# A change to a kernel

A Trainium2 kernel in raw Bass. Each change is traced through the code before it is run; then its result is given, and at the end why.

## The inputs

From the reference program:

~~~python
D_MODEL = 1024
BATCH = 1
SEQ = 256
DEPTH = 1
D_MIX = D_MODEL
HEAD_DIM = 64
G_WIDTH = D_MIX // 4
R_WIDTH = 3 * D_MIX // 8
M_WIDTH = D_MIX - G_WIDTH - R_WIDTH
G_HEADS = G_WIDTH // HEAD_DIM
R_HEADS = R_WIDTH // HEAD_DIM
M_HEADS = M_WIDTH // HEAD_DIM
CHUNK = 128
W_LORA = 64
A_LORA = 64
G_LORA = 128
CONV_K = 3
G_PROJ = 2 * G_WIDTH
R_PROJ = 3 * R_WIDTH + W_LORA + A_LORA + G_LORA
M_PROJ = 4 * M_WIDTH + 4 * M_HEADS
P_IN = G_PROJ + R_PROJ + M_PROJ
N_EXPERTS = 32
TOP_K = 4
D_FF = D_MODEL
SWIGLU_LIMIT = 7.0
SWIGLU_ALPHA = 1.702
MOE_BLOCK = 256
LN_EPS = 1e-5
RWKV_GN_EPS = 64e-5
DEEPNORM_ALPHA = (2 * DEPTH) ** 0.25
DEEPNORM_BETA = (8 * DEPTH) ** -0.25
kernel_name = 'hybrid_gmlp_rwkv7_mlstm_moe_encoder'
~~~

The reference program's inputs, by name, type and shape:

~~~text
x: float32 [1, 256, 1024]
w_in: float32 [1, 1024, 3480]
gmlp_ln_g: float32 [1, 256]
gmlp_ln_b: float32 [1, 256]
gmlp_ws: float32 [1, 4, 128, 128]
gmlp_bs: float32 [1, 4, 128]
rwkv_mu: float32 [1, 2, 1408]
rwkv_w0: float32 [1, 2, 384]
rwkv_w2: float32 [1, 2, 64, 384]
rwkv_a0: float32 [1, 2, 384]
rwkv_a2: float32 [1, 2, 64, 384]
rwkv_g2: float32 [1, 128, 384]
rwkv_k_k: float32 [1, 384]
rwkv_k_a: float32 [1, 384]
rwkv_r_k: float32 [1, 6, 64]
rwkv_ln_g: float32 [1, 384]
rwkv_ln_b: float32 [1, 384]
mlstm_conv_w: float32 [1, 3, 768]
mlstm_conv_b: float32 [1, 768]
mlstm_gate_b: float32 [1, 24]
mlstm_ln_g: float32 [1, 384]
w_out: float32 [1, 1024, 1024]
ln1_g: float32 [1, 1024]
ln1_b: float32 [1, 1024]
router_w: float32 [1, 1024, 32]
router_b: float32 [1, 32]
exp_w1: float32 [1, 32, 1024, 2048]
exp_b1: float32 [1, 32, 2048]
exp_w2: float32 [1, 32, 1024, 1024]
exp_b2: float32 [1, 32, 1024]
ln2_g: float32 [1, 1024]
ln2_b: float32 [1, 1024]
~~~

## The kernel

This version passes the check below. Parts that the changes do not touch are left out, as marked.

~~~python
import numpy as np
import concourse.bass as bass
from concourse import mybir
from contextlib import ExitStack
P = 128
D = 1024
S = 256
KD = D // P
NCH = S // P
HD = 64
RH = 6
RW = RH * HD
NP = RH // 2
GW = 256
NE = 32
# ... lines 16 to 18 left out
NBUF = 10
ROUNDS = 3
LOADS = 19
FIXED_E = 25
MAXPASS = S // SLOTS
F = 1024
# ... lines 25 to 51 left out
        before = (row < col) if d == 0 else (row > col)
# ... lines 53 to 71 left out
T_TILES = ([("C", 0, "v", 2), ("C", 128, "wa", 0), ("C", 256, "gd", 0)]
           + [("A", 128 * i, "rk"[i // 3], i % 3) for i in range(4)]
           + [("B", 0, "k", 1), ("B", 128, "k", 2), ("B", 256, "v", 0), ("B", 384, "v", 1)]
           + [("D", 128 * i, "m", i) for i in range(4)] + [("E", 0, "m", 4), ("E", 128, "m", 5)])
# ... lines 76 to 78 left out
PIECES = {"C": (R0 + 1024, 384, 2), "A": (R0, 512, 3), "B": (R0 + 512, 512, 4), "D": (M0, 512, 5),
          "E": (M0 + 512, 256, 0), "F": (M0 + 768, 384, 1), "G": (M0 + 1152, 408, 0), "H": (0, 512, 1)}
OUT_ORDER = ((0, 1), (5, 6), (2, 3), (7, 4))
TOK_TILES = [(p, c) for p in "FGH" for c in range(NCH)]
def encoder_kernel(nc, t, out, dbg=None):
# ... lines 84 to 89 left out
    with ctx:
        def sem(name):
            return ctx.enter_context(nc.semaphore(name))
# ... lines 93 to 96 left out
        bank = [ctx.enter_context(nc.psum_tensor(f"bank{i}", [P, 512], f32)) for i in range(8)]
        npass_i = ctx.enter_context(nc.sbuf_tensor("npass_i", [P, 1], i32))
        top = [0]
        def carve(n):
            o = top[0]
            top[0] += n
            assert top[0] <= POOLN, top[0]
            return o
        def view(o, *shape):
            n = int(np.prod(shape))
            a = pool_t[:, o:o + n]
            names = "abcd"[:len(shape)]
            if len(shape) == 1:
                return a
            return a.rearrange(f"p ({' '.join(names)}) -> p {' '.join(names)}",
                               **{k: v for k, v in zip(names[1:], shape[1:])})
# ... lines 113 to 131 left out
        x_tok = view(carve(2048), NCH, D)
        o_xT = carve(2048)
        xT = view(o_xT, KD, S)
        o_grp = carve(2048)
        grp = view(o_grp, NCH, D)
# ... lines 137 to 161 left out
        top[0] = o_even + SLOT + KD * NE + NE + 2 * KD - NP * S
# ... lines 163 to 219 left out
            kt_.append(rview(4, o + 1024, 2, NCH, P))
            bt_.append(rview(4, o + 1536, 2, NCH, P))
        ar_.append(view(o_si, 2, NCH, 2, P))
        kt_.append(rview(3, 1536, 2, NCH, P))
        bt_.append(rview(3, 2560, 2, NCH, P))
# ... lines 225 to 237 stand in the diff
        mlg = view(carve(NCH * NE), NCH, NE)
        mcum = view(carve(NCH * NE), NCH, NE)
        msk = view(carve(NCH * NE), NCH, NE)
        gates = view(carve(NCH * NE), NCH, NE)
        al_id = view(carve(P), P)
        o_fixed = o_even + SLOT
        assert top[0] <= o_fixed + 4 * D
        top[0] = o_fixed + 5 * D
        fixed_w1 = view(o_fixed, 2, 2 * F)
        fixed_w2 = view(o_fixed + 4 * D, 1, D)
        posm = view(carve(NCH * (NE * MAXPASS + 1)), NCH, NE * MAXPASS + 1)
        gatex = view(carve(NCH * (NE * MAXPASS + 1)), NCH, NE * MAXPASS + 1)
        small = view(carve(32), 32)
        bias = view(carve(F), F)
# ... lines 252 to 254 left out
        esel = view(carve(SLOTS), SLOTS)
        all_gT = (kst[:, C_ONES:C_ONES + P], hot[:, 0:P])
        gsel = view(carve(NCH * P), NCH, P)
        o_xs = carve(512)
        xs = view(o_xs, 4, P)
# ... lines 260 to 270 stand in the diff
        BUF = ((False, o_even), (True, 4), (True, 5), (True, 2), (True, 3), (False, POOLN - SLOT), (False, o_cst),
               (True, 0), (True, 1), (False, o_xT))
        def buffer(b, *shape):
            in_ring, o = BUF[b]
            return rview(o, 0, *shape) if in_ring else view(o, *shape)
        w1b = [buffer(b, 2, 2 * F) for b in range(NBUF)]
        w2b = [buffer(b, 4, D) for b in range(NBUF)]
        lne = buffer(5, 2, 2, D)[:, 0]
# ... lines 279 to 281 left out
        stream = [r for r in read_order if r != (FIXED_E, 0)]
        nth = {r: n for n, r in enumerate(stream)}
        assert len(stream) == NBUF * LOADS + 1
# ... lines 285 to 330 left out
        s_piece = {p: sem(f"w_in_{p}_loaded") for p in PIECES}
        s_wout = sem("w_out_loaded")
        s_late = sem("x_and_ln1_rows_loaded")
        s_rw = sem("router_weights_loaded")
        s_rws = sem("router_gain_sums_ready")
# ... lines 336 to 342 stand in the diff
        s_lora = sem("lora_inputs_ready")
        s_z = sem("z_done")
        s_sig = sem("z_sigmoid_done")
        s_vtr = sem("v_transposed")
        s_vev = sem("vtok_evacuated")
# ... lines 348 to 401 left out
        s_x1e = sem("residual_sumT_evacuated")
        s_lg = sem("logits_done")
        s_rexp_in = sem("router_exp_ready")
        s_rexp = sem("router_exp_done")
        s_msk = sem("expert_mask_ready")
# ... lines 407 to 413 stand in the diff
        s_gts = sem("gate_selection_transposed")
        s_gtev = sem("gate_selection_evacuated")
        s_w1 = sem("w1_piece_used")
        s_w1h = sem("first_rows_of_piece_used")
        s_gsum = sem("gate_half_summed")
# ... lines 419 to 421 left out
        s_w2 = sem("w2_piece_used")
        s_yev = sem("expert_out_evacuated")
# ... lines 424 to 426 left out
        s_fin = sem("x2_half_ready")
        s_cen = sem("last_half_centred")
        s_finp = sem("last_x2_half_ready")
        s_row = [sem(f"row_load{j}_landed") for j in range(5)]
# ... lines 431 to 436 left out
        s_gtr2 = sem("tokens_transposed")
        s_htr = sem("hidden_transposed")
        s_htev = sem("hiddenT_evacuated")
        s_hm = sem("up_half_clipped_or_gate_half_done")
# ... lines 441 to 446 left out
        s_spr = sem("ln2_rows_spread")
        s_spe = sem("ln2_second_halves_copied")
# ... lines 449 to 452 left out
        s_al = sem("scaled_identity_and_epsilon_ready")
# ... lines 454 to 456 left out
        s_ach = sem("act_step")
        s_pch = sem("pool_step")
        w_out = t["w_out"][0].rearrange("(k p) n -> p k n", p=P)
        ew1 = t["exp_w1"][0].rearrange("e (q p j) n -> e q p j n", p=P, j=2)
# ... lines 461 to 469 left out
        def _(sp):
            def load_piece(p):
                _, n, slot = PIECES[p]
                sp.dma_start(rview(slot, 0, KD * n), t["w_in_" + p]).then_inc(s_piece[p], 16)
            x_T = t["x_T"].rearrange("p (k s) -> p k s", k=KD)
            sp.dma_start(xT[:, 0:4], x_T[:, 0:4]).then_inc(s_xT[0], 16)
            _, n, slot = PIECES["C"]
            sp.dma_start(rview(slot, 0, KD * P), t["w_in_C"][:, 0:KD * P]).then_inc(s_first, 16)
            sp.dma_start(xT[:, 4:8], x_T[:, 4:8]).then_inc(s_xT[1], 16)
            sp.dma_start(rview(slot, KD * P, KD * (n - P)), t["w_in_C"][:, KD * P:]).then_inc(s_piece["C"], 16)
# ... lines 480 to 484 left out
            load_piece("F")
# ... lines 486 to 494 left out
            def load(n, e, q):
                src, dst = (ew1[e][q], w1b[n % NBUF]) if q < 4 else (ew2[e][q - 4], w2b[n % NBUF])
                sp.dma_start(dst, src).then_inc(s_buf[n % NBUF], 16)
            def used(it, q):
                if q < 4:
                    sp.wait_ge(s_w1, it * 4 + q + 1)
                else:
                    sp.wait_ge(s_w2, it * 2 + q - 3)
            def weight_stream(it0, half0):
                e, q = stream[NBUF]
                sp.wait_ge(s_w1h, half0)
                sp.dma_start(w2b[0][:, 0:2], ew2[e][q - 4][:, 0:2]).then_inc(s_row[0], 16)
                used(it0, 0)
                sp.dma_start(w2b[0][:, 2:4], ew2[e][q - 4][:, 2:4]).then_inc(s_buf[0], 16)
                for n in range(NBUF + 1, NBUF + 4):
                    used(it0, n - NBUF)
                    load(n, *stream[n])
                e, q = stream[NBUF + 4]
                sp.wait_ge(s_w1h, half0 + 1)
                sp.dma_start(w1b[4][:, 0], ew1[e][q][:, 0]).then_inc(s_row[1], 16)
                used(it0, 4)
                sp.dma_start(w1b[4][:, 1], ew1[e][q][:, 1]).then_inc(s_buf[4], 16)
                first = NBUF + 5
                per, rounds = 6 * GROUP, (6 * FIXED_E - first) // (6 * GROUP)
                with sp.Fori(0, rounds) as g:
                    for j in range(5, per + 5):
                        used(it0 + g * GROUP + j // 6, j % 6)
                        load(NBUF + j, g * GROUP + (NBUF + j) // 6, (NBUF + j) % 6)
                for n in range(first + per * rounds, len(stream)):
                    e, q = stream[n - NBUF]
# ... lines 525 to 530 stand in the diff
                    if (e, q) in parts:
                        for signal, r0, r1 in parts[e, q]:
                            sp.dma_start(w2b[n % NBUF][:, r0:r1], ew2[e][q - 4][:, r0:r1]).then_inc(signal, 16)
                    else:
                        load(n, e, q)
            sp.wait_ge(s_ops, NP)
            load(0, 0, 0)
# ... lines 538 to 543 left out
            load(1, 0, 1)
            sp.wait_ge(s_arg, RH)
            load(2, 0, 2)
            sp.wait_ge(s_o, NP)
            load(3, 0, 3)
            sp.wait_ge(s_ot, NP)
            load(4, 0, 4)
            sp.wait_ge(s_grp, 7)
            sp.dma_start(lnr, ln_rows[:, 0:2]).then_inc(s_late, 16)
            for g in range(2):
                sp.dma_start(bias[NE * g:NE * g + NE], t["exp_b1"][0][:, F * g:F * g + F]).then_inc(s_bias, 16)
            for g in (2, 3):
                sp.dma_start(bias[NE * g:NE * g + NE], t["exp_b2"][0]).then_inc(s_bias, 16)
            load(5, 0, 5)
            load(6, 1, 0)
            sp.dma_start(fixed_w2, ew2[FIXED_E][1][:, 3:4]).then_inc(s_fixed, 16)
            for h in range(2):
                sp.wait_ge(s_mix, 3 + h)
# ... lines 562 to 570 stand in the diff
            sp.dma_start(fixed_w1[:, 1:2], ew1[FIXED_E][0][:, 1:2]).then_inc(s_fixed, 16)
            weight_stream(0, 1)
            npass = sp.value_load(npass_i[0:1, 0:1], min_val=1, max_val=MAXPASS)
            with sp.If(npass > 1):
                with sp.Fori(1, npass) as p:
                    sp.wait_ge(s_w2, p * (2 * NE))
                    for n in range(NBUF):
                        load(n, *stream[n])
                    weight_stream(p * NE, p * (2 * FIXED_E // GROUP) + 1)
            for n in range(4):
                if n < 3:
                    sp.wait_ge(s_fin, n + 1)
# ... lines 583 to 588 left out
        def _(act):
            A = nc.scalar.activation
            roots = [0]
            achain = [2]
# ... lines 593 to 595 left out
            for dst, o in ((lora2.rearrange("p d c -> p (d c)"), 0), (g2, 2 * RW), (wsT.rearrange("p g q -> p (g q)"), 3 * RW)):
                act.dma_start(dst, t["small_weights"][:, o:o + dst.shape[1]]).then_inc(s_small, 16)
            def base_of(i):
# ... lines 599 to 602 left out
                if i < NR:
                    if i == 0:
                        act.wait_ge(s_par, 16)
                        act.wait_ge(s_own, 1)
                    m = MU_COL[kind] + (j if kind in "rkv" else 0)
                    A(base[:, i % 2], bank[i % 4][:, 0:S], ACT.Copy, scale=own[:, m:m + 1]).then_inc(s_base, 1)
                else:
                    A(base[:, i % 2], bank[i % 4][:, 0:S], ACT.Identity, bias=par("cb", j),
                      scale=par("cw", 6 + j)).then_inc(s_base, 1)
# ... lines 612 to 637 left out
            A(kk, kk, ACT.Ln).then_inc(s_ach, 1)
            act.wait_ge(s_ach, 1)
            A(kk, kk, ACT.Exp, scale=-0.5).then_inc(s_kkd, 1)
            act.wait_ge(s_vtr, 1)
            A(vtok[:, 0], bank[4][:, 0:RW], ACT.Copy)
            A(vtok[:, 1], bank[5][:, 0:RW], ACT.Copy).then_inc(s_vev, 1)
# ... lines 644 to 646 left out
            A(gate_r[:, 0], bank[6][:, 0:RW], ACT.Copy)
            A(gate_r[:, 1], bank[7][:, 0:RW], ACT.Copy).then_inc(s_vev, 1)
            def inv_root(which):
# ... lines 650 to 652 left out
                A(v, v, ACT.Ln).then_inc(s_ach, 1)
                achain[0] += 1
                act.wait_ge(s_ach, achain[0])
                A(v, v, ACT.Exp, scale=-0.5).then_inc(s_std, 1)
            def key_scales(pt):
# ... lines 658 to 660 left out
                A(b["rrk"], rT[:, pt], ACT.Copy, scale=par("rk", pt))
                A(b["kka"], kT[:, pt], ACT.Copy, scale=par("ka", pt)).then_inc(s_ksc, 1)
            def decay_exps(pt):
                b = prep_[pt]
                act.wait_ge(s_rel, pt + 1)
                A(b["inv"], b["srel"], ACT.Exp, scale=KAPPA)
                A(b["inc"], b["srel"], ACT.Exp, scale=-KAPPA)
                A(gam[:, pt], gam[:, pt], ACT.Exp, scale=-KAPPA)
                A(b["exc"], b["exc"], ACT.Exp, scale=-KAPPA).then_inc(s_exp, 1)
            def token_values(j):
                act.wait_ge(s_proj, NT + j + 1)
                A(mv[:, j, :, 0:HD], bank[(NT + j) % 4][:, 0:RW].rearrange("p (h e) -> p h e", h=RH),
                  ACT.Copy).then_inc(s_base, 1)
            def out_gates(j):
# ... lines 675 to 677 left out
                A(gt[:, j - 2], b[:, RW:RW + 24], ACT.Copy).then_inc(s_base, 1)
# ... lines 679 to 697 left out
            A(row1[0:6], row1[0:6], ACT.Exp, scale=-1.0).then_inc(s_ach, 1)
            act.wait_ge(s_ach, 2)
# ... lines 700 to 712 left out
            def factors(h):
                act.wait_ge(s_arg, h + 1)
                A(ebuf, ebuf, ACT.Exp, scale=-1.0).then_inc(s_de, 1)
            def turned_in(pt, n, d):
                act.wait_ge(s_xn, 2 * NL * pt + 2 * n + d + 1)
                y = pview(1 + 4 * d, 0, 4, P)
                if n < NL - 1:
                    A(by_late(ym[:, d], d, n + 1), split(y, d, n + 1), ACT.Copy).then_inc(s_xup, 1)
                else:
                    A(ym[:, d], y, ACT.Copy).then_inc(s_xup, 1)
            def identities():
                for d in range(2):
                    A(ym[:, d], ident.unsqueeze(1).broadcast_to([P, 4, P]), ACT.Copy).then_inc(s_yid, 1)
            act.wait_ge(s_ops, NP - 1)
            identities()
            for pt in range(NP):
                for n in range(1, NL):
# ... lines 730 to 732 left out
                    for d in range(2):
                        act.wait_ge(s_tt, 12 * pt + 2 * n + d - 1)
                        A(tT[:, d], pview(4 * d + 2, 0, 2, P), ACT.Copy).then_inc(s_tev, 1)
                        if n == 2:
                            A(bktok[:, d], pview(4 * d + 2, 256, 2, P), ACT.Copy).then_inc(s_bkev, 1)
                    if n == 3:
                        if pt == 0:
                            act.wait_ge(s_gcol, 1)
                            A(emt, emt, ACT.Exp, scale=-1.0).then_inc(s_gcev, 1)
# ... lines 742 to 750 left out
                for step in range(2):
                    for d in range(2):
                        c = d if step == 0 else 1 - d
                        act.wait_ge(s_w, 4 * pt + 2 * step + d + 1)
                        A(wbuf[:, d, c::2], pview(4 * d, 0, 2, HD), ACT.Copy).then_inc(s_wev, 1)
                    if step == 0:
                        factors(2 * pt + 1)
                    for d in range(2):
                        c = d if step == 0 else 1 - d
                        act.wait_ge(s_u, 4 * pt + 2 * step + d + 1)
                        A(ubuf[:, d, c::2], pview(4 * d + 2, 256, 4, HD)[:, c::2], ACT.Copy).then_inc(s_uev, 1)
                    if step == 0:
                        for d in range(2):
                            act.wait_ge(s_h, 2 * pt + d + 1)
                            for h in range(2):
                                hp = slice(HD * h, HD * h + HD)
                                last = A(hst[hp, d, hp], bank[4 * d][hp, 0:HD], ACT.Copy, scale=gam[hp, pt, d:d + 1])
                            last.then_inc(s_hev, 1)
                act.wait_ge(s_o, pt + 1)
                A(oT, pview(3, 0, NCH, P), ACT.Copy).then_inc(s_oTe, 1)
                if pt < NP - 1:
                    identities()
            for g in range(3):
                act.wait_ge(s_gT, g + 1)
                A(xT[:, 2 * g:2 * g + 2, :], pview(g, 0, 2, S), ACT.Copy).then_inc(s_gTe, 1)
# ... lines 776 to 778 left out
            A(xT[:, 6:8, :], pview(3, 0, 2, S), ACT.Copy).then_inc(s_gTe, 1)
            def wide_root(n):
                act.wait_ge(s_var2, n)
                v = mvar[:, (n - 1) % 2, 1:2]
                achain[0] += 1
                A(v, v, ACT.Ln).then_inc(s_ach, 1)
                act.wait_ge(s_ach, achain[0])
                A(v, v, ACT.Exp, scale=-0.5).then_inc(s_std2, 1)
            def turned_back(n):
                act.wait_ge(s_x1t, n + 1)
                c, q = n // 2, n % 2
                A(xT[:, 4 * q:4 * q + 4, P * c:P * c + P], pview(n, 0, 4, P), ACT.Copy).then_inc(s_x1e, 1)
# ... lines 791 to 794 left out
            for c in range(NCH):
                act.wait_ge(s_rexp_in, c + 1)
                last = A(gates[:, c], lg[:, c], ACT.Exp, bias=small[:, c:c + 1])
            last.then_inc(s_rexp, 1)
            nc.scalar.preload_act_table_set("sigmoid_and_others")
            act.wait_ge(s_moe, 1)
# ... lines 801 to 808 stand in the diff
                A(gT, bank[b][:, 0:S], ACT.Copy).then_inc(s_gtev, 1)
            def all_gates_turned(p):
                act.wait_ge(s_gpt, p + 1)
# ... lines 812 to 830 stand in the diff
                tokens(p * NE)
# ... lines 832 to 867 stand in the diff
            act.wait_ge(s_ach, achain[0])
# ... lines 869 to 875 stand in the diff
            mm = nc.tensor.matmul
            tr = nc.tensor.transpose
            loaded = []
            def piece_ready(p):
                if p not in loaded:
                    pe.wait_ge(s_piece[p], 16)
                    loaded.append(p)
# ... lines 883 to 888 left out
            def t_tile(i):
# ... lines 890 to 896 left out
                w = rview(PIECES[p][2], KD * col, KD, P)
                for k in range(KD):
                    if i == 0 and k == 4:
                        pe.wait_ge(s_xT[1], 16)
                    last = mm(bank[i % 4][:, 0:S], w[:, k], xT[:, k], start=(k == 0), stop=(k == KD - 1))
                last.then_inc(s_proj, 1)
            def tok_tile(j):
# ... lines 904 to 907 left out
                w = rview(PIECES[p][2], 0, KD, n)
                for k in range(KD):
                    last = mm(bank[(NT + j) % 4][:, 0:n], xT[:, k, P * c:P * c + P], w[:, k, :],
                              start=(k == 0), stop=(k == KD - 1))
# ... lines 912 to 1166 left out
            def out_proj(c, hf, ks):
                for k in ks:
                    last = mm(bank[4 + 2 * c + hf][:, :], xT[:, k, P * c:P * c + P],
                              wout[hf][:, OUT_ORDER[k // 2][k % 2]], start=(k == 0), stop=(k == KD - 1))
                if k == KD - 1:
# ... lines 1172 to 1175 left out
                    last = tr(pview(n, 0, 4, P)[:, k], x_tok[:, c, P * (4 * q + k):P * (4 * q + k + 1)], ident)
                last.then_inc(s_x1t, 1)
            def logits(c, q):
                pe.wait_ge(s_x1e, 2 * c + q + 1)
                for k in range(4 * q, 4 * q + 4):
                    last = mm(bank[4 + c][:, 0:NE], xT[:, k, P * c:P * c + P], rwg[:, 0, k], start=(k == 0),
# ... lines 1182 to 1190 stand in the diff
            weigh(2 * NP - 1)
            scans_turned(NP - 1, 6)
            for g in range(3):
                turn_group(g)
            pe.wait_ge(s_gTe, 3)
            for hf in range(2):
# ... lines 1197 to 1204 left out
            out_proj(1, 0, range(2, KD))
# ... lines 1206 to 1211 left out
            logits(0, 1)
            out_proj(1, 1, (4, 5))
            pe.wait_ge(s_y, 3)
            pe.wait_ge(s_rwr, 1)
            turn_sum(2)
            out_proj(1, 1, (6, 7))
# ... lines 1218 to 1223 stand in the diff
            pe.wait_ge(s_msk, 1)
# ... lines 1225 to 1232 stand in the diff
            def gather_rows():
                for c in range(NCH):
                    for hf in range(2):
                        last = mm(bank[7][SLOTS * hf:SLOTS * hf + SLOTS, :], sel[:, c], x_tok[:, c, 512 * hf:512 * hf + 512],
                                  start=(c == 0), stop=(c == NCH - 1))
                last.then_inc(s_gath, 1)
            def gather_turn(n):
                pe.wait_ge(s_xsr, n)
                for j in range(4):
                    o = 256 * (j // 2) + j % 2
                    last = tr(pview(6, 0, 4, P)[:, j], xsr[:, o:o + 255:2], ident)
                last.then_inc(s_gtr2, 1)
            def combine(c, stop, done=None, last_to=None):
                for hf in range(2):
                    hp = slice(SLOTS * hf, SLOTS * hf + SLOTS)
                    last = mm(bank[2 * c + hf][:, :], gT[hp, P * c:P * c + P], ysb[hp, :], start=False, stop=stop,
                              skip_group_check=True)
                    if done is not None:
                        last.then_inc(done, 1)
                if last_to is not None:
                    last.then_inc(last_to, 1)
            def bias_rows(kinds, stop=False):
                for g in kinds:
                    gp = slice(NE * g, NE * g + NE)
                    for hf in range(2):
# ... lines 1258 to 1264 stand in the diff
                    for n, (g, k) in enumerate(order):
                        lhs = xs[:, k % 4, SLOTS * (k // 4):SLOTS * (k // 4) + SLOTS]
                        for hf in range(2):
                            hp = slice(SLOTS * hf, SLOTS * hf + SLOTS)
                            o = F * g + 512 * hf
                            last = mm(bank[4 + g][hp, :], lhs, row(k % 2)[:, o:o + 512], start=False,
                                      stop=(k == KD - 1), skip_group_check=(k < 2))
                        if q == 0 and n == 1 and half_used:
                            last.then_inc(s_w1h, 1)
# ... lines 1274 to 1284 stand in the diff
                              hidden[:, k % 4, SLOTS * (k // 4):SLOTS * (k // 4) + SLOTS],
                              w[:, 512 * hf:512 * hf + 512], start=(k == 0), stop=(k == KD - 1))
                return last
            def second_layer_half(h, loaded, hidden, b, half_used=False, rest=None):
# ... lines 1289 to 1295 stand in the diff
                last.then_inc(s_w2, 1)
            def gather_next(it):
                pe.wait_ge(s_sel, it + 1)
                gather_rows()
            def turn_gates(it, b):
                pe.wait_ge(s_gsel, it + 1)
                for c in range(NCH):
                    last = tr(bank[b][:, P * c:P * c + P], gsel[:, c], ident)
                last.then_inc(s_gts, 1)
# ... lines 1305 to 1309 left out
            def next_biases(it):
                pe.wait_ge(s_esel, it + 2)
                pe.wait_ge(s_hm, it * 2 + 1)
                bias_rows((0, 1)).then_inc(s_esu, 1)
# ... lines 1314 to 1319 left out
            def all_out_biases():
                for c in range(NCH):
                    for hf in range(2):
                        gp = slice(NE * (2 + hf), NE * (3 + hf))
                        mm(bank[2 * c + hf][:, :], all_gT[c][gp], bias[gp, 512 * hf:512 * hf + 512], start=False, stop=False,
                           skip_group_check=True)
# ... lines 1326 to 1334 stand in the diff
                    if (e, q) == (FIXED_E, 5):
                        return lambda j: w2b[n % NBUF][:, j] if j < 3 else fixed_w2[:, 0]
                    return lambda j: (w1b if q < 4 else w2b)[n % NBUF][:, j]
# ... lines 1338 to 1348 stand in the diff
                gather_turn(it + 2)
# ... lines 1350 to 1372 stand in the diff
                    w2_row(j, xs, 5, row(j))
                pe.wait_ge(s_yev, a + 2)
                combine(0, False)
                combine(1, False, last_to=s_comb)
                pe.wait_ge(s_row[2], p * 16 + 16)
                for j in range(2, 4):
                    last = w2_row(j, xs, 5, row(j))
                last.then_inc(s_w2, 1)
                w = w2b[nth[NE - 1, 5] % NBUF]
                for i, rows in ((0, (0, 1)), (3, (2,)), (4, (3,))):
                    pe.wait_ge(s_row[i], p * 16 + 16 if i else p * 32 + 32)
                    for j in rows:
                        last = w2_row(4 + j, xs, 5, w[:, j])
                last.then_inc(s_w2, 1)
                pe.wait_ge(s_gtev, b + 1)
            residual(1)
            pe.wait_ge(s_bias, 64)
            pe.wait_ge(s_moe, 1)
# ... lines 1391 to 1399 stand in the diff
                with pe.Fori(0, FIXED_E // GROUP) as g:
                    for m in range(GROUP):
                        expert(p * NE + g * GROUP + m, pieces_of(None, m, base + g * (16 * ROUNDS), p * 32 + 16), p, m == 0)
                for e in range(FIXED_E // GROUP * GROUP, NE - 2):
                    expert(p * NE + e, pieces_of(e, e, base), p, False)
# ... lines 1405 to 1410 stand in the diff
            for half in range(2):
                for j in range(4):
                    for i in (2 * half, 2 * half + 1):
                        r = slice(32 * i, 32 * i + 4)
                        one_row = ident[r, 32 * i + j:32 * i + j + 1].broadcast_to([4, P])
                        last = mm(bank[4 + i][:, P * j:P * j + P], one_row, lnraw[r], start=True, stop=True, skip_group_check=True)
                last.then_inc(s_spr, 1)
        @block.gpsimd
        def _(pool):
# ... lines 1420 to 1458 left out
            nc.gpsimd.memset(ysb, 0.0).then_inc(s_yev, 1)
            pool.wait_ge(s_pos, 1)
            rows4 = t["ln_rows"][0, 2 * D:4 * D].rearrange("(a q n) -> a q n", a=4, q=4)
# ... lines 1462 to 1464 left out
            pool.wait_ge(s_spe, 2)
            pool.wait_ge(s_cen, 1)
            step(nc.gpsimd.tensor_tensor(xe, xe, lne[:, 0, 512:1024], ALU.mult))
            pool.wait_ge(s_spe, 3)
            nc.gpsimd.tensor_tensor(xe, xe, lne[:, 1, 512:1024], ALU.add).then_inc(s_finp, 1)
        @block.vector
        def _(dve):
# ... lines 1472 to 1499 left out
            V.tensor_scalar(own, own, 1.0, None, ALU.add).then_inc(s_own, 1)
            def shifted(i):
# ... lines 1502 to 1504 left out
                if i < NR:
                    m = MU_COL[kind] + (j if kind in "rkv" else 0)
                    prev, nxt = par("mu0", m), par("mu1", m)
                    dst = {"r": rT, "k": kT, "v": vT}[kind][:, j] if kind in "rkv" else {"wa": wa, "gd": gd}[kind]
                else:
                    prev, nxt = par("cw", j), par("cw", 12 + j)
                    dst = qk[:, j]
                link(V.scalar_tensor_tensor(b[:, 1:S], src[:, 0:S - 1], prev, b[:, 1:S], ALU.mult, ALU.add))
                V.scalar_tensor_tensor(dst[:, 0:S - 1], src[:, 1:S], nxt, b[:, 0:S - 1], ALU.mult, ALU.add)
                V.tensor_copy(dst[:, S - 1:S], b[:, S - 1:S]).then_inc(s_shift, 1)
# ... lines 1515 to 1639 left out
            def divide(h):
# ... lines 1641 to 1646 left out
                link(V.reciprocal(rec, den))
# ... lines 1648 to 1773 left out
            V.tensor_scalar(al_id, ident, ALPHA, None, ALU.mult).then_inc(s_al, 1)
            V.memset(small[:, 20:21], LN_EPS).then_inc(s_al, 1)
# ... lines 1776 to 1789 left out
            def centred(c):
                link(V.bn_aggr(mvar[:, c], bns[:, c].rearrange("p a b -> p (a b)")))
                V.tensor_scalar(mvar[:, c, 1:2], mvar[:, c, 1:2], LN_EPS, None, ALU.add).then_inc(s_var2, 1)
                for hf in range(2):
                    last = V.scalar_tensor_tensor(half(grp, c, hf), half(x_tok, c, hf), mvar[:, c, 0:1],
                                                  lnr[:, 0, 512 * hf:512 * hf + 512], ALU.subtract, ALU.mult)
                link(last)
                dve.wait_ge(s_std2, c + 1)
            def scaled(c):
                dve.wait_ge(s_x1t, 2 * c + 2)
                V.scalar_tensor_tensor(x_tok[:, c], grp[:, c], mvar[:, c, 1:2], lnr[:, 1], ALU.mult,
                                       ALU.add).then_inc(s_x1, 1)
            def choose(c):
                dve.wait_ge(s_lg, c + 1)
                link(V.scalar_tensor_tensor(lg[:, c], rrow[:, 0], mvar[:, c, 0:1], bank[4 + c][:, 0:NE], ALU.mult, ALU.add))
                link(V.scalar_tensor_tensor(lg[:, c], lg[:, c], mvar[:, c, 1:2], rrow[:, 1], ALU.mult, ALU.add))
# ... lines 1806 to 1808 left out
                V.tensor_tensor(msk[:, c], mlg[:, c], lg[:, c], ALU.not_equal).then_inc(s_msk, 1)
                V.tensor_scalar(small[:, c:c + 1], mx[:, c, 0:1], -1.0, None, ALU.mult).then_inc(s_rexp_in, 1)
# ... lines 1811 to 1827 left out
            choose(1)
            scaled(1)
            dve.wait_ge(s_pos, 1)
            dve.wait_ge(s_msk, NCH)
            link(V.tensor_reduce(small[:, 12:13], bank[4][:, 0:NE], X, ALU.max))
# ... lines 1833 to 1839 stand in the diff
                last = V.tensor_scalar(posm[:, :, NE * i:NE * i + NE], mcum, -1.0 - SLOTS * i, None, ALU.add)
                if i == 0:
                    link(last)
# ... lines 1843 to 1848 stand in the diff
            link(V.reciprocal(small[:, 8:10], small[:, 8:10]))
            link(V.tensor_tensor(gates, gates, spread(small[:, 8:10], NE), ALU.mult))
            for i in range(MAXPASS):
                V.tensor_copy(gatex[:, :, NE * i:NE * i + NE], gates)
            V.memset(posm[:, :, NE * MAXPASS:], -1.0)
            link(V.memset(gatex[:, :, NE * MAXPASS:], 0.0))
            nc.vector.sem_inc(s_moe, 1)
            dve.wait_ge(s_moe, 2)
            npass = dve.value_load(npass_i[0:1, 0:1], min_val=1, max_val=MAXPASS)
            with dve.Fori(0, npass) as p:
                with dve.Fori(0, NE) as e:
# ... lines 1860 to 1871 left out
                                    ALU.mult).then_inc(s_esel, 1)
                    dve.wait_ge(s_gsum, it + 1)
                    V.tensor_scalar(hr, bank[4][:, :], 7.0, None, ALU.min).then_inc(s_hg, 1)
                    dve.wait_ge(s_w1, it * 4 + 4)
                    V.tensor_scalar(ur, bank[5][:, :], 7.0, -7.0, ALU.min, ALU.max).then_inc(s_hm, 1)
                    dve.wait_ge(s_hs, it + 1)
# ... lines 1878 to 1883 stand in the diff
                last = V.bn_stats(bns[:, c, hf], bank[n][:, :])
                if hf:
                    link(last)
                    V.bn_aggr(mvar[:, c], bns[:, c].rearrange("p a b -> p (a b)")).then_inc(s_var2, 1)
            def centred_half(n):
# ... lines 1889 to 1891 left out
                dve.wait_ge(s_spe, 1 + n % 2)
                V.scalar_tensor_tensor(x_tok[:, c, cols], bank[n][:, :], mvar[:, c, 0:1], lne[:, 0, cols], ALU.subtract,
                                       ALU.mult).then_inc(s_dch, 1)
                return steps[0]
            def scaled_half(n, centred_at):
# ... lines 1897 to 1899 left out
                dve.wait_ge(s_spr, 2)
                V.scalar_tensor_tensor(x_tok[:, c, cols], x_tok[:, c, cols], mvar[:, c, 1:2], bank[6 + n % 2][:, :], ALU.mult,
                                       ALU.add).then_inc(s_fin, 1)
# ... lines 1903 to 1909 left out
def kernel(**inputs):
# ... lines 1911 to 1924 left out
    laid("x_T", given("x")[0].T.reshape(KD, P, S).transpose(1, 0, 2).reshape(P, KD * S))
    w_in = given("w_in")[0].reshape(KD, P, PIN)
    for p, (c0, n, _) in PIECES.items():
        w = w_in[:, :, c0:c0 + n]
        if p in "CABDE":
            w = w.reshape(KD, P, n // P, P).transpose(1, 2, 0, 3)
        else:
            w = w.transpose(1, 0, 2)
        laid("w_in_" + p, w.reshape(P, KD * n))
# ... lines 1934 to 1941 left out
    g, b = (np.asarray(inputs[n]).reshape(KD, P).T for n in ("ln1_g", "ln1_b"))
    arrays["in_ln1_cols"] = np.ascontiguousarray(np.concatenate([g, b], axis=1))
    t["ln1_cols"] = nc.dram_tensor("in_ln1_cols", (P, 2 * KD), f32, kind="ExternalInput").ap()
    rows = np.concatenate([np.asarray(inputs[n]).reshape(-1) for n in ("ln1_g", "ln1_b", "ln2_g", "ln2_b")])
    arrays["in_ln_rows"] = np.ascontiguousarray(np.broadcast_to(rows, (P, 4 * D)))
    t["ln_rows"] = nc.dram_tensor("in_ln_rows", (P, 4 * D), f32, kind="ExternalInput").ap()
    arrays["in_consts"] = constants()
    t["consts"] = nc.dram_tensor("in_consts", (P, NCONST), f32, kind="ExternalInput").ap()
    out = nc.dram_tensor("out", (1, S, D), f32, kind="ExternalOutput").ap()
    dbg = {"grp": nc.dram_tensor("dbg_grp", (S, D), f32, kind="ExternalOutput").ap()} if DEBUG else None
# ... lines 1952 to 1954 left out
~~~

## The check

Each version is built for the chip and then run in the instruction-level simulator with its race detector on. The run must end, and the outputs must be finite and agree with the reference within bounds. A version can fail by a data race, a semaphore race, a deadlock, NaN or inf, wrong values, a read of memory that it has not written, or a refusal by the build. The simulator fills memory that was never written with NaN and refuses most reads of bytes that still belong to an earlier tile.

## Change 1, to the kernel above

~~~diff
--- before.py
+++ after.py
@@ -225,13 +225,14 @@
         wout = [rview(h, 0, KD, 512) for h in range(2)]
         top[0] = o_even + SLOT
         assert o_cst == o_xT + SLOT
+        LN_GAP = 2 * F - (2 * KD * NE + KD * NE + NE + 2 * KD + 2 * NE + D)
         rw = view(carve(KD * NE), KD, NE)
         rb = view(carve(NE), NE)
         lncol = view(carve(2 * KD), 2, KD)
         rwg = view(carve(2 * KD * NE), 2, KD, NE)
         rsum = view(carve(2 * NE), 2, NE)
+        lnr = view(carve(2 * (D + LN_GAP)), 2, D + LN_GAP)[:, :, 0:D]
         rrow = view(carve(2 * NE), 2, NE)
-        lnr = view(carve(2 * D), 2, D)
         lg = view(carve(NCH * NE), NCH, NE)
         mx = view(carve(NCH * 8), NCH, 8)
         mr = view(carve(NCH * 8), NCH, 8)
@@ -260,11 +261,9 @@
         ur = view(o_xs, 512)
         gT = view(carve(S), S)
         hr = view(carve(512), 512)
-        o_xsr = carve(512)
-        xsr, hT_last = view(o_xsr, 512), view(o_xsr, 4, P)
-        o_sg = carve(512)
-        sg = ysb = view(o_sg, 512)
-        hT = view(o_sg, 4, P)
+        sg = xsr = view(carve(512), 512)
+        o_hT = carve(512)
+        hT, ysb = view(o_hT, 4, P), view(o_hT, 512)
         bns = view(carve(2 * NCH * 6), NCH, 2, 6)
         mvar = view(carve(4), NCH, 2)
         assert top[0] + SLOT <= POOLN
@@ -336,7 +335,7 @@
         s_rwb = sem("router_rows_summed")
         s_rwr = sem("router_rows_read")
         s_y = sem("residual_sum_ready")
-        s_own = sem("own_weights_ready")
+        s_own = sem("own_weights_or_last_out_half_ready")
         s_proj = sem("proj_tile_done")
         s_base = sem("proj_tile_read_by_act")
         s_shift = sem("proj_tile_shifted")
@@ -407,7 +406,7 @@
         s_pos = sem("positions_done")
         s_moe = sem("routing_ready")
         s_buf = [sem(f"buffer{b}_loaded") for b in range(NBUF)]
-        s_fixed = sem("fixed_rows_loaded")
+        s_fixed = sem("fixed_and_split_rows_loaded")
         s_sel = sem("selection_ready")
         s_gath = sem("tokens_gathered")
         s_xs = sem("tokens_evacuated")
@@ -525,6 +524,7 @@
                     used(it0 + e, q)
                     e, q = stream[n]
                     parts = {(FIXED_E, 5): ((s_buf[n % NBUF], 0, 3),),
+                             (NE - 2, 4): ((s_buf[n % NBUF], 0, 2), (s_fixed, 2, 4)),
                              (NE - 2, 5): ((s_buf[n % NBUF], 0, 2), (s_row[1], 2, 4)),
                              (NE - 1, 4): ((s_buf[n % NBUF], 0, 2), (s_row[2], 2, 4)),
                              (NE - 1, 5): ((s_row[0], 0, 2), (s_row[3], 2, 3), (s_row[4], 3, 4))}
@@ -562,9 +562,11 @@
                 load(7 + h, 1, 1 + h)
             sp.wait_ge(s_x1e, 2 * NCH)
             sp.wait_ge(s_lg, NCH)
+            sp.dma_start(w1b[9][:, 0], ew1[1][3][:, 0]).then_inc(s_fixed, 16)
+            sp.wait_ge(s_msk, NCH)
+            sp.dma_start(fixed_w1[:, 0:1], ew1[FIXED_E][0][:, 0:1]).then_inc(s_fixed, 16)
             sp.wait_ge(s_x1, NCH)
-            load(9, 1, 3)
-            sp.dma_start(fixed_w1[:, 0:1], ew1[FIXED_E][0][:, 0:1]).then_inc(s_fixed, 16)
+            sp.dma_start(w1b[9][:, 1], ew1[1][3][:, 1]).then_inc(s_buf[9], 16)
             sp.wait_ge(s_rexp, 1)
             sp.wait_ge(s_moe, 2)
             sp.wait_ge(s_gath, 1)
@@ -801,8 +803,10 @@
             def gate_sigmoid(it):
                 act.wait_ge(s_hg, it + 1)
                 A(sg, hr, ACT.Sigmoid, scale=1.702).then_inc(s_hs, 1)
-            def token_rows(it):
+            def token_rows(it, older=None):
                 act.wait_ge(s_gath, it + 1)
+                if older is not None:
+                    act.wait_ge(s_hm, older * 2 + 2)
                 A(xsr, bank[7][:, :], ACT.Copy).then_inc(s_xsr, 1)
             def gate_turned(it, b):
                 act.wait_ge(s_gts, it + 1)
@@ -812,19 +816,17 @@
                 for c in range(NCH):
                     last = A(all_gT[c][2 * NE:], bank[7][2 * NE:, P * c:P * c + P], ACT.Copy, scale=small[2 * NE:, 13:14])
                 last.then_inc(s_gpe, 1)
-            def hidden_turned(it, dst, b, read=None):
+            def hidden_turned(it, dst, b):
                 act.wait_ge(s_htr, it + 1)
-                if read is not None:
-                    act.wait_ge(s_gtr2, read + 1)
                 A(dst, pview(b, 0, 4, P), ACT.Copy).then_inc(s_htev, 1)
             def tokens(it, after=None):
                 act.wait_ge(s_gtr2, it + 1)
                 if after is not None:
                     act.wait_ge(s_ht, after + 1)
                 A(xs, pview(6, 0, 4, P), ACT.Copy).then_inc(s_xs, 1)
-            def expert_out(it, b):
+            def expert_out(it, b, n=512):
                 act.wait_ge(s_w2, it * 2 + 2)
-                A(ysb, bank[b][:, :], ACT.Copy).then_inc(s_yev, 1)
+                A(ysb[:, 0:n], bank[b][:, 0:n], ACT.Copy).then_inc(s_yev, 1)
             npass = act.value_load(npass_i[0:1, 0:1], min_val=1, max_val=MAXPASS)
             with act.Fori(0, npass) as p:
                 token_rows(p * NE)
@@ -832,36 +834,39 @@
                 all_gates_turned(p)
                 with act.Fori(0, NE - 2) as e:
                     it = p * NE + e
+                    gate_sigmoid(it)
+                    token_rows(it + 1, it)
                     gate_turned(it, 6)
-                    gate_sigmoid(it)
-                    token_rows(it + 1)
                     hidden_turned(it, hT, 7)
                     tokens(it + 1, it)
                     expert_out(it, 7)
                 a, b = p * NE + (NE - 2), p * NE + (NE - 1)
+                gate_sigmoid(a)
+                token_rows(b, a)
                 gate_turned(a, 6)
-                gate_sigmoid(a)
-                token_rows(b)
-                hidden_turned(a, hT_last, 7, b)
+                hidden_turned(a, hT, 7)
                 tokens(b, a)
                 gate_sigmoid(b)
                 hidden_turned(b, xs, 4)
                 expert_out(a, 7)
                 act.wait_ge(s_comb, p + 1)
                 gate_turned(b, 6)
-                expert_out(b, 5)
+                expert_out(b, 5, 256)
             nc.scalar.preload_act_table_set("natural_log_exp_and_others")
             act.wait_ge(s_al, 2)
-            act.wait_ge(s_spr, 1)
             for c in range(NCH):
-                A(lne[:, 0, 512 * c:512 * c + 512], bank[4 + c][:, :], ACT.Copy).then_inc(s_spe, 1)
                 act.wait_ge(s_var2, NCH + c + 1)
                 v = mvar[:, c, 1:2]
-                A(small[:, 22 + c:23 + c], mvar[:, c, 0:1], ACT.Copy, scale=-1.0).then_inc(s_ach, 1)
+                if c:
+                    A(small[:, 23:24], mvar[:, c, 0:1], ACT.Copy, scale=-1.0).then_inc(s_ach, 1)
                 A(v, v, ACT.Ln, bias=small[:, 20:21]).then_inc(s_ach, 1)
-                achain[0] += 2
+                achain[0] += 1 + c
                 act.wait_ge(s_ach, achain[0])
                 A(v, v, ACT.Exp, scale=-0.5).then_inc(s_std2, 1)
+                if c == 0:
+                    act.wait_ge(s_spr, 1)
+                    for i in range(2):
+                        A(lne[:, 0, 512 * i:512 * i + 512], bank[4 + i][:, :], ACT.Copy).then_inc(s_spe, 1)
             act.wait_ge(s_std2, 2 * NCH)
             achain[0] += 1
             A(small[:, 23:24], small[:, 23:24], ACT.Copy, scale=mvar[:, 1, 1:2]).then_inc(s_ach, 1)
@@ -869,7 +874,6 @@
             A(x_tok[:, 1, 512:1024], bank[3][:, :], ACT.Identity, bias=small[:, 23:24],
               scale=mvar[:, 1, 1:2]).then_inc(s_cen, 1)
             act.wait_ge(s_spr, 2)
-            act.wait_ge(s_fin, 2)
             A(lne[:, 1, 512:1024], bank[7][:, :], ACT.Copy).then_inc(s_spe, 1)
         @block.tensor
         def _(pe):
@@ -1182,9 +1186,9 @@
                               stop=(k == KD - 1))
                 if q:
                     last.then_inc(s_lg, 1)
-            def residual(c):
+            def residual(c, halves=range(2)):
                 pe.wait_ge(s_x1, c + 1)
-                for hf in range(2):
+                for hf in halves:
                     mm(bank[2 * c + hf][:, :], al_id, x_tok[:, c, 512 * hf:512 * hf + 512], start=True, stop=False,
                        skip_group_check=True)
             pe.wait_ge(s_wout, 32)
@@ -1218,6 +1222,8 @@
             logits(1, 0)
             pe.wait_ge(s_y, 4)
             turn_sum(3)
+            pe.wait_ge(s_al, 1)
+            residual(0, (0,))
             logits(1, 1)
             place, base_of_c1 = (bank[6][:, NE * i:NE * i + NE] for i in range(2))
             total = bank[4][:, 0:NE]
@@ -1225,8 +1231,7 @@
             mm(place, tri0, msk[:, 0], start=True, stop=True)
             mm(base_of_c1, ones, msk[:, 0], start=True, stop=False)
             mm(total, ones, msk[:, 0], start=True, stop=False)
-            pe.wait_ge(s_al, 1)
-            residual(0)
+            residual(0, (1,))
             pe.wait_ge(s_msk, 2)
             mm(base_of_c1, tri0, msk[:, 1], start=False, stop=True)
             mm(total, ones, msk[:, 1], start=False, stop=True).then_inc(s_pos, 1)
@@ -1258,7 +1263,7 @@
                         last = mm(bank[4 + g][SLOTS * hf:SLOTS * hf + SLOTS, :], esel[gp],
                                   bias[gp, 512 * hf:512 * hf + 512], start=True, stop=stop)
                 return last
-            def first_layer(loaded, with_combine, half_used=False):
+            def first_layer(loaded, half_used=False, gates_of=None):
                 for q in range(4):
                     row = loaded(q)
                     order = [(g, k) for k in (0, 1) for g in range(2)] if q == 0 else [(g, 2 * q + i) for g in range(2) for i in range(2)]
@@ -1274,11 +1279,12 @@
                         if q == 3 and n == 1:
                             last.then_inc(s_gsum, 1)
                     last.then_inc(s_w1, 1)
-                    if q == 1 and with_combine is not None:
-                        pe.wait_ge(s_yev, with_combine + 1)
-                        for c in range(NCH):
-                            combine(c, False)
-                        turn_gates(with_combine, 6)
+                    if q == 1 and gates_of is not None:
+                        turn_gates(gates_of, 6)
+            def combine_older(it):
+                pe.wait_ge(s_yev, it + 1)
+                for c in range(NCH):
+                    combine(c, False)
             def w2_row(k, hidden, b, w):
                 for hf in range(2):
                     last = mm(bank[b][SLOTS * hf:SLOTS * hf + SLOTS, :],
@@ -1289,7 +1295,7 @@
                 row = loaded(4 + h)
                 for j in range(4):
                     if j == 2 and rest is not None:
-                        pe.wait_ge(s_row[1], rest)
+                        pe.wait_ge(*rest)
                     last = w2_row(4 * h + j, hidden, b, row(j))
                     if j == 1 and half_used:
                         last.then_inc(s_w1h, 1)
@@ -1326,9 +1332,11 @@
             def pieces_of(e, m, base, lead=None):
                 def loaded(q):
                     if (e, q) == (FIXED_E, 0):
-                        pe.wait_ge(s_fixed, 48)
+                        pe.wait_ge(s_fixed, 64)
                         return lambda j: fixed_w1[:, j]
                     n = nth[m, q]
+                    if n == 9:
+                        pe.wait_ge(s_fixed, 64)
                     if lead is not None and n in (NBUF, NBUF + 4):
                         pe.wait_ge(s_row[n // 4 % 2], lead)
                     pe.wait_ge(s_buf[n % NBUF], base + (16 * (n // NBUF) + 16))
@@ -1338,11 +1346,12 @@
                 return loaded
             def expert(it, loaded, p, half_used):
                 pe.wait_ge(s_xs, it + 1)
-                first_layer(loaded, it, half_used)
+                first_layer(loaded, half_used)
+                combine_older(it)
                 if half_used:
                     pe.wait_ge(s_gpe, p + 1)
                 gather_next(it + 1)
-                next_biases(it)
+                turn_gates(it, 6)
                 pe.wait_ge(s_xsr, it + 2)
                 turn_hidden(it, 7)
                 pe.wait_ge(s_gtev, it + 1)
@@ -1350,23 +1359,25 @@
                 pe.wait_ge(s_htev, it + 1)
                 second_layer_half(0, loaded, hT, 7, half_used)
                 second_layer_half(1, loaded, hT, 7)
+                next_biases(it)
             def last_two(a, b, base, p):
                 of_a, of_b = (pieces_of(e, e, base) for e in (NE - 2, NE - 1))
                 pe.wait_ge(s_xs, a + 1)
-                first_layer(of_a, a)
+                first_layer(of_a)
+                combine_older(a)
                 gather_next(a + 1)
-                next_biases(a)
+                turn_gates(a, 6)
                 pe.wait_ge(s_xsr, a + 2)
                 turn_hidden(a, 7)
                 pe.wait_ge(s_gtev, a + 1)
                 gather_turn(a + 2)
+                next_biases(a)
                 pe.wait_ge(s_xs, b + 1)
-                first_layer(of_b, None)
+                first_layer(of_b, gates_of=b)
                 pe.wait_ge(s_htev, a + 1)
-                second_layer_half(0, of_a, hT_last, 7)
+                second_layer_half(0, of_a, hT, 7, rest=(s_fixed, p * 16 + 80))
                 turn_hidden(b, 4)
-                turn_gates(b, 6)
-                second_layer_half(1, of_a, hT_last, 7, rest=p * 32 + 32)
+                second_layer_half(1, of_a, hT, 7, rest=(s_row[1], p * 32 + 32))
                 pe.wait_ge(s_htev, b + 1)
                 row = of_b(4)
                 for j in range(2):
@@ -1391,9 +1402,10 @@
             npass = pe.value_load(npass_i[0:1, 0:1], min_val=1, max_val=MAXPASS)
             with pe.Fori(0, npass) as p:
                 base = p * (16 * LOADS)
+                pe.wait_ge(s_yev, p * NE + 1)
+                pe.wait_ge(s_own, p + 1)
                 gather_next(p * NE)
                 pe.wait_ge(s_esel, p * NE + 1)
-                pe.wait_ge(s_yev, p * NE + 1)
                 bias_rows((0, 1)).then_inc(s_esu, 1)
                 gather_turn(p * NE + 1)
                 turn_all_gates()
@@ -1405,6 +1417,7 @@
                 all_out_biases()
                 last_two(p * NE + (NE - 2), p * NE + (NE - 1), base, p)
             pe.wait_ge(s_yev, npass * NE + 1)
+            pe.wait_ge(s_own, npass + 1)
             for c in range(NCH):
                 combine(c, True, s_all)
             pe.wait_ge(s_late2, 64)
@@ -1833,7 +1846,6 @@
             link(V.tensor_scalar(small[:, 16:16 + MAXPASS], iota[:, 0:SLOTS:SLOTS // MAXPASS], float(MAXPASS),
                                  small[:, 12:13], ALU.mult, ALU.is_lt))
             link(V.tensor_reduce(small[:, 12:13], small[:, 16:16 + MAXPASS], X, ALU.add))
-            V.reciprocal(small[:, 13:14], small[:, 12:13])
             V.tensor_scalar(npass_i[:, :], small[:, 12:13], 0.0, None, ALU.add).then_inc(s_moe, 1)
             link(V.scalar_tensor_tensor(mcum, pview(6, 0, NCH, NE), 1.0, msk, ALU.add, ALU.mult))
             for i in range(MAXPASS):
@@ -1843,6 +1855,7 @@
                     for c in range(NCH):
                         last = V.tensor_scalar(sel[:, c], iota[:, 0:SLOTS], posm[:, c, 0:1], None, ALU.is_equal)
                     last.then_inc(s_sel, 1)
+            V.reciprocal(small[:, 13:14], small[:, 12:13])
             dve.wait_ge(s_rexp, 1)
             link(V.tensor_tensor(gates, gates, msk, ALU.mult))
             link(V.tensor_reduce(small[:, 8:10], gates, X, ALU.add))
@@ -1878,6 +1891,8 @@
                     V.tensor_tensor(hr, hr, sg, ALU.mult).then_inc(s_hm, 1)
                     dve.wait_ge(s_hm, it * 2 + 2)
                     V.scalar_tensor_tensor(hr, ur, 1.0, hr, ALU.add, ALU.mult).then_inc(s_ht, 1)
+                dve.wait_ge(s_w2, p * (2 * NE) + 2 * NE)
+                V.tensor_copy(ysb[:, 256:512], bank[5][:, 256:512]).then_inc(s_own, 1)
             halves = [(c, hf) for c in range(NCH) for hf in range(2)]
             for n, (c, hf) in enumerate(halves):
                 dve.wait_ge(s_all, n + 1)
~~~

### Trace

1. The hunks, in order.
- Layout: `lnr` gets row stride `D + LN_GAP` and moves ahead of `rrow`.
- `sg` now aliases `xsr`; `hT` aliases `ysb`; `hT_last` is gone.
- `s_own`, `s_fixed` renamed.
- SP: piece (30,4) split onto `s_buf` and `s_fixed`; load 9 split into rows onto `s_fixed` and `s_buf[9]`.
- ACT: `token_rows` waits on `s_hm`; `hidden_turned` loses `read`; loop reordered; `expert_out(b, 5, 256)`; the tail drops `act.wait_ge(s_fin, 2)`.
- PE: `residual(0, (0,))` earlier; `combine_older` split out; `s_fixed` waits 64 and `p*16+80`; `turn_gates` and `next_biases` moved; `s_own` waits added.
- DVE: `reciprocal` moved; new copy of bank 5 columns 256:512 into `ysb`.

2. Layout. LN_GAP = 2048 − (512+256+32+16+64+1024) = 144. Offsets from `o_fixed`: rw 0–256, rb to 288, lncol to 304, rwg to 816, rsum to 880, lnr row 0 at 880–1904, row 1 at 880+1168 = 2048 to 3072, carve ends 3216. `rrow` is now 3216–3280, then lg and the rest. Growth is 288 floats; the old end was roughly 3500 with `al_id`, still under 4096. `fixed_w1[:, 0]` spans 0–2048 and covers rw, rwg, rsum and lnr row 0. Its DMA now waits on `s_lg` 2, `s_x1e` 4 and `s_msk` 2. The last lnr[0] reader is `centred(1)` on DVE, linked before `choose(1)` raises `s_msk` to 2. `scaled(1)` reads lnr[1] at 2048, outside row 0. `choose(1)` reads `rrow`, now outside too.

3. Load 9. Buffer 9 is `o_xT`, 4096 floats: row 0 is xT (2048), row 1 is grp. xT's last readers are `logits`, covered by `s_lg` 2. Row 1 waits on `s_x1` 2, after `scaled(1)` reads grp. Covered.

4. Counting `s_fixed` (`s_fixed` uses printed in full): fixed_w2 +16, w1b[9] row 0 +16, fixed_w1 row 0 +16, row 1 +16: 64. The (30,4) second part adds 16 per pass. Can the fifth increment help meet a wait of 64? That DMA follows `used(it0 + e, q)` for the stream entry ten earlier, an expert near 28–29. PE reaches that only after passing `s_fixed >= 64` at expert 1 (n = 9). So 64 means exactly the four. With GROUP dividing 25 (ROUNDS 3 × NBUF 10 = 6 × 5, GROUP 5), `n == 9` occurs in every group trip at m = 1, q = 3; the first trip is the one that matters. In pass p ≥ 1, `load(9)` is whole on `s_buf[9]`. `p*16+80`: pass 0 gives 80, pass 1 gives 96, each matching one more part. `s_row[n // 4 % 2]` is unchanged.

Does the early wait deadlock? fixed_w1 row 1 is issued after `s_rexp`, `s_moe` 2, `s_gath` 1, all before expert 0's `weight_stream`. No cycle.

5. `sg = xsr`. Per expert `it`: ACT `gate_sigmoid(it)` writes sg; DVE reads it and raises `s_hm` to 2it+2; `token_rows(it+1, it)` waits for that before writing xsr. PE `gather_turn(it+2)` reads xsr and raises `s_gtr2` to it+2; ACT `tokens(it+1)` waits on it before the next `gate_sigmoid(it+1)`. For it = 0 the prologue `tokens(0)` waits on `s_gtr2` 1. At the pass start `token_rows(p*NE)` has no `older`; the previous `hidden_turned(b)` waited on `s_htr`, after `turn_hidden(b)`, whose body is left out.

6. `hT = ysb`. Write by `hidden_turned(it)` against `combine_older(it)` reading ysb: `turn_hidden(it)` comes later on PE, and the Trainium skill, TensorE, states matmuls complete in program order, so `s_htr` covers the combine. `expert_out(it)` waits on `s_w2` 2it+2, after the hT reads. In `last_two`, `expert_out(a)` waits on `s_w2` 62, after `second_layer_half(1, of_a, hT…)`. `combine_older(it)` waits `s_yev` it+1: memset 1 plus one per expert; it = 0 reads zeros.

Across passes: the old code combined expert b of pass p−1 inside the first `first_layer` of pass p; `combine_older(p*32)` does the same, with both halves of ysb covered by `s_yev` and `s_own`. gT at that point holds gates of it−1, since `gate_turned(it)` waits on `s_gts` it+1, issued after the combine.

7. Deadlock check in one expert. ACT: sigmoid(it) needs `s_hg`; token_rows needs `s_gath` it+2 and `s_hm` 2it+2 (DVE needs `s_w1` 4it+4 and `s_hs`); PE issues `gather_next`, `turn_gates`, then waits `s_xsr` it+2. All satisfiable in order. `gather_next(it+1)` needs `s_sel` it+2; where DVE produces it is in left-out lines 1860–1871. `next_biases(it)` moved to the end needs `s_esel` it+2, and the old order already needed it earlier. DVE lines waiting on `s_esu` are left out.

8. Bank 7 and bank 6. `gather_rows` for it+1 writes bank 7 after `combine_older(it)` waited on `s_yev` it+1, the read by `expert_out(it−1)`. `turn_gates(it, 6)`: the previous bank 6 reader `tokens(it)` is covered by `s_xs` it+1. `gather_turn` waits on `s_gtev` it+1. In `last_two`, `turn_gates(b, 6)` inside `first_layer(of_b)` follows `s_xs` b+1; ACT reads it after `s_comb`. `next_biases(a)` rewrites banks 4 and 5 after `s_hm` 2a+1, which follows both DVE reads on that queue's increments (`s_hg` earlier, bank 5 at `s_hm`).

9. The new DVE copy. ACT `expert_out(b, 5, 256)`: `act.wait_ge(s_w2, it*2+2)` = 64p+64, then reads `bank[5][:, 0:256]`. DVE: `dve.wait_ge(s_w2, p*64 + 64)`, then reads `bank[5][:, 256:512]`. Same threshold, same bank, all 128 partitions. Is either ordered against the other? ACT's earlier waits are `s_comb`, `s_gts`; DVE's are its loop, ended by `s_ht`. No semaphore links the two instructions. The Trainium skill, PSUM — Partial Sum Buffer, states that a ScalarE read with a VectorE read on one bank and quadrant collides even at disjoint columns. Both are released by the same increment, so they overlap. This is a PSUM bank conflict in pass 0.

The ysb write itself: `s_w2` 64 follows `combine` on PE, so the write-after-read holds. `s_own` counts: 1 initial, +1 per pass; waits p+1 and npass+1 agree.

10. Tail. With `wait_ge(s_fin, 2)` removed, ACT reads all of bank 7 after `s_spr` 2. DVE `scaled_half(n)` for odd n reads `bank[6 + n % 2]` = bank 7 after `s_spr` 2 and raises `s_fin`; n = 1 gives `s_fin` 2. ACT's preceding wait `s_std2` 4 is its own count. A second unordered ACT/DVE read pair on bank 7, unless DVE waits left out at 1897–1899 close it. The lne copies moved after the Exp read banks 4 and 5 after `s_spr` 1; DVE's `centred_half` waits on `s_spe`.

11. Rest. `residual(0, (0,))` writes bank 0 after `s_x1` 1; bank 0 was read by `turned_back(0)`, covered by `logits` waits on `s_x1e`. The moved `reciprocal` writes small[13] before linked steps and `sem_inc(s_moe)`; ACT reads it after `s_gpt`, and PE after `s_moe`. `achain` adds 1 then 2, matching the increments.

12. Weighing. Layout, `s_fixed` counts and aliases close. The first fault expected is step 9: ACT and DVE read bank 5 released by the same `s_w2` value with nothing between them, on every schedule unordered. Step 10 is a second of the same kind, later. The forecast is a PSUM bank conflict reported as a race; the doubt is whether the detector counts read against read at disjoint columns.

Verdict before the run: it fails with a data race (chance of passing: 30 in 100).

### Result

The version failed with a data race.

~~~text
PsumBankConflict: PSUM bank conflict (core 0): Activation READ(bank5) and the earlier DVE READ(bank5) both use PSUM bank 5, partitions 0-31, and nothing orders them: the earlier instruction is DVE instruction #725 and engine Activation is only synchronized with DVE instructions through #724.
Prior Instruction I-5135 : DVE TensorCopy wait:S[w2_piece_used]>=R[DVE_tmp_5132] out=[dt.float32@pool_set+24165:[[28620, 128], [1, 256]]] in=[dt.float32@bank5_set+256:[[512, 128], [1, 256]]]  update:S[own_weights_or_last_out_half_ready]++1
Current Instruction I-1754 : ACT Activation wait:S[w2_piece_used]>=R[Activation_tmp_1751] out=[dt.float32@pool_set+23909:[[28620, 128], [1, 256]]] in=[dt.float32@bank5_set:[[512, 128], [1, 256]], 0, 1, 0] func=ActivationFunctionType.Copy  update:S[expert_out_evacuated]++1
~~~

## Trying a fix

Step 9 found it: `s_w2` releases Activation I-1754 and DVE I-5135 (#725) together on bank 5, partitions 0-31; Activation knows DVE only through #724. Splitting at `SLOTS` gives disjoint quadrants without a new wait. Step 10's bank 7 pair needs `s_fin` 2 back.

~~~diff
--- before.py
+++ after.py
@@ -825,7 +825,7 @@
                     act.wait_ge(s_ht, after + 1)
                 A(xs, pview(6, 0, 4, P), ACT.Copy).then_inc(s_xs, 1)
-            def expert_out(it, b, n=512):
+            def expert_out(it, b, n=P):
                 act.wait_ge(s_w2, it * 2 + 2)
-                A(ysb[:, 0:n], bank[b][:, 0:n], ACT.Copy).then_inc(s_yev, 1)
+                A(ysb[0:n, :], bank[b][0:n, :], ACT.Copy).then_inc(s_yev, 1)
             npass = act.value_load(npass_i[0:1, 0:1], min_val=1, max_val=MAXPASS)
             with act.Fori(0, npass) as p:
@@ -852,5 +852,5 @@
                 act.wait_ge(s_comb, p + 1)
                 gate_turned(b, 6)
-                expert_out(b, 5, 256)
+                expert_out(b, 5, SLOTS)
             nc.scalar.preload_act_table_set("natural_log_exp_and_others")
             act.wait_ge(s_al, 2)
@@ -875,4 +875,5 @@
               scale=mvar[:, 1, 1:2]).then_inc(s_cen, 1)
             act.wait_ge(s_spr, 2)
+            act.wait_ge(s_fin, 2)
             A(lne[:, 1, 512:1024], bank[7][:, :], ACT.Copy).then_inc(s_spe, 1)
         @block.tensor
@@ -1893,5 +1894,5 @@
                     V.scalar_tensor_tensor(hr, ur, 1.0, hr, ALU.add, ALU.mult).then_inc(s_ht, 1)
                 dve.wait_ge(s_w2, p * (2 * NE) + 2 * NE)
-                V.tensor_copy(ysb[:, 256:512], bank[5][:, 256:512]).then_inc(s_own, 1)
+                V.tensor_copy(ysb[SLOTS:P, :], bank[5][SLOTS:P, :]).then_inc(s_own, 1)
             halves = [(c, hf) for c in range(NCH) for hf in range(2)]
             for n, (c, hf) in enumerate(halves):
~~~

The two copies still cover all of `ysb`, in different quadrants of bank 5, and no count changes, so `combine` stays guarded by `s_yev` and `s_own`. The restored `s_fin` wait stood in the passing version after the same earlier increments, so a deadlock is unlikely. `SLOTS` is taken as 64, half of `P`. The remaining risk is a fault in the tail or a later pass that the first stop hid. Chance of passing: 83 in 100.

The patched version passed the check.

The run confirms that the bank 5 conflict is gone (not run on a chip). The patch cures it: each engine now reads other quadrants, with no new wait. It gives up the split by columns, so each copy spans all 512, and takes back the removal of `act.wait_ge(s_fin, 2)`. No run tested that hunk alone; step 10's conflict is likely but not settled, as `scaled_half`'s waits are partly left out. `SLOTS` as 64 was assumed, its definition being left out. "the same earlier increments" is not exact: the change drops one `s_ach` increment.

## Why change 1 failed

The deciding rule is in the Trainium skill, PSUM — Partial Sum Buffer: two engines on one bank × quadrant collide, reads against reads and at disjoint columns included, while different quadrants of one bank do not. By that page a chip is harmed too when the reads overlap: status 1004 and mostly wrong read data (not run). Before the change this evacuation was ACT's alone, so no second reader needed ordering.

The trace in hindsight. The forecast was right, by the right cause. Step 9 decided it: both waits recount to 64p+64, and the message names that pair. Step 11's "and PE after `s_moe`" is not supported: no printed PE line reads small[13], and `pe.wait_ge(s_moe, 1)` is met by the write of `npass_i`, which now comes before the moved `reciprocal`. The doubt of step 12 is settled: the detector counts read against read at disjoint columns. The second fault that step 10 suspected on bank 7 was not reached by the failing run, and the patched version has `act.wait_ge(s_fin, 2)` back, so the failure without it is not run. Steps 5, 7 and 10 rested on left-out lines (`turn_hidden`, the DVE selection code, the waits in `scaled_half`); step 4 inferred GROUP = 5, and step 2 placed `centred(1)` before `choose(1)`, though its call is not printed.

To carry over. When a PSUM evacuation is split between ScalarE and VectorE, check whether both halves lie in one bank × quadrant and whether a semaphore orders the two reads against each other; waiting on the same producer count orders neither against the other. A split at a quadrant or bank boundary needs no such order.
